# A change to a kernel

A Trainium2 kernel in Tile. Each change is traced through the code before it is run; then its result is given, and at the end why.

## The inputs

From the reference program:

~~~python
D_MODEL = 1024
BATCH = 1
SEQ = 1024
DEPTH = 1
CHUNK = 64
LEFT_CHUNKS = 8
BAND = (LEFT_CHUNKS + 1) * CHUNK
ATT_HEADS = 8
ATT_HEAD_DIM = 64
ATT_WIDTH = ATT_HEADS * ATT_HEAD_DIM
MAX_REL_DIST = 128
SGU_CHUNK = 128
SGU_GROUPS = 4
SGU_WIDTH = 512
SGU_GROUP_DIM = SGU_WIDTH // SGU_GROUPS
N_BRANCHES = 2
IN_WIDTH = 3 * ATT_WIDTH + 2 * SGU_WIDTH + N_BRANCHES * D_MODEL
D_FF = -(-(8 * D_MODEL) // (3 * 256)) * 256
EPS = 1e-6
kernel_name = "hybrid_chunk_attn_sgu_block"
_first_inputs = setup_inputs
_narrow_inputs = setup_inputs
~~~

The reference program's inputs, by name, type and shape:

~~~text
x: float32 [1, 1024, 1024]
norm_mix: float32 [1, 1024]
w_in: float32 [1, 1024, 4608]
att_rel_bias: float32 [1, 8, 257]
sgu_norm_gain: float32 [1, 512]
sgu_norm_bias: float32 [1, 512]
sgu_w: float32 [1, 4, 128, 128]
sgu_b: float32 [1, 4, 128]
w_br_att: float32 [1, 512, 1024]
w_br_sgu: float32 [1, 512, 1024]
b_gate: float32 [1, 2, 1024]
w_out: float32 [1, 1024, 1024]
norm_ffn: float32 [1, 1024]
w_ffn_in: float32 [1, 1024, 5632]
w_ffn_out: float32 [1, 2816, 1024]
norm_final: float32 [1024]
~~~

## The kernel

This version passes the check below.

~~~python
from contextlib import ExitStack
import numpy as np
import concourse.bass as bass
import concourse.tile as tile
from concourse import mybir
from concourse._compat import with_exitstack
from concourse.masks import make_identity
F32 = mybir.dt.float32
F32R = mybir.dt.float32r
AF = mybir.ActivationFunctionType
OP = mybir.AluOpType
P = 128
D = 1024
S = 1024
KB = D // P
HALF = 512
NT = S // P
HEADS = 8
DH = 64
PAIRS = HEADS // 2
BANDT = 5
GROUPS = 4
DFF = 2816
FB = DFF // P
CHUNKS = ((0, 8), (8, 14), (14, 18), (18, 22))
EPS = 1e-6
NEG = -1e30
GELU_A = 0.044715
GELU_C = 0.7978845608028654
@with_exitstack
def encoder_block(ctx: ExitStack, tc: tile.TileContext, xT, w_in, w_v, w_vs, w_att, w_sgu, w_out,
                  w_ffn_in, w_ffn_out, rel, sgu_wT, sgu_rows, sgu_b, vecs, out):
    nc = tc.nc
    PSUM = bass.MemoryType.PSUM
    const = ctx.enter_context(tc.tile_pool(name="const", bufs=1))
    slots = ctx.enter_context(tc.tile_pool(name="slots", bufs=36))
    wpool = ctx.enter_context(tc.tile_pool(name="wpool", bufs=2))
    tmps = ctx.enter_context(tc.tile_pool(name="tmps", bufs=5))
    small = ctx.enter_context(tc.tile_pool(name="small", bufs=4))
    dram = ctx.enter_context(tc.tile_pool(name="dram", bufs=1, space=bass.MemoryType.DRAM))
    mixer = ctx.enter_context(ExitStack())
    more = mixer.enter_context(tc.tile_pool(name="more", bufs=3))
    ps_d = ctx.enter_context(tc.tile_pool(name="ps_d", bufs=3, space=PSUM))
    banks = ctx.enter_context(ExitStack())
    ps_w = banks.enter_context(tc.tile_pool(name="ps_w", bufs=1, space=PSUM))
    ctx.enter_context(tc.manual_schedule())
    def slot(name, shape=(P, S), dt=F32, pool=slots):
        return pool.tile(list(shape), dt, name=name, tag="slot")
    def tmp(name, shape=(P, HALF), dt=F32):
        return tmps.tile(list(shape), dt, name=name, tag="tmp")
    psum = {"wide": ps_w, "dense": [ps_d], "n": 0}
    def dense_ps(name):
        pools = psum["dense"]
        psum["n"] += 1
        return pools[psum["n"] % len(pools)].tile([P, HALF], F32, name=name, tag="dense")
    def wide_ps(name, tag, shape=(P, S)):
        if psum["wide"] is None:
            return dense_ps(name)
        return psum["wide"].tile(list(shape), F32, name=name, tag=tag)
    units = []
    def block(name, src, cols, keep=None):
        units.append(dict(name=name, src=src, cols=cols, keep=keep))
        return units[-1]
    state = {"dma": 0, "split": 0}
    def two_slots(name, pool=slots):
        return [slot(f"{name}_{part}", dt=F32R, pool=pool) for part in ("hi", "lo")]
    def weight_parts(name, pool=wpool):
        return [pool.tile([P, D], F32R, name=f"{name}_{part}", tag=part) for part in ("hi", "lo")]
    def dma_to(n):
        while state["dma"] < min(n, len(units)):
            u = units[state["dma"]]
            u["raw"] = wpool.tile([P, u["cols"]], F32, name=u["name"] + "_raw", tag="raw")
            nc.sync.dma_start(u["raw"], u["src"])
            state["dma"] += 1
    def split_to(n):
        while state["split"] < min(n, len(units)):
            u = units[state["split"]]
            dma_to(state["split"] + 1)
            u["hi"], u["lo"] = (u["keep"] or weight_parts)(u["name"])
            u["hi"], u["lo"] = u["hi"][:, :u["cols"]], u["lo"][:, :u["cols"]]
            nc.scalar.copy(u["hi"], u["raw"])
            nc.gpsimd.tensor_tensor(out=u["lo"], in0=u["raw"], in1=u["hi"].bitcast(F32), op=OP.subtract)
            state["split"] += 1
    def begin(u):
        n = units.index(u)
        split_to(n + 1)
        dma_to(n + 3)
        split_to(n + 2)
    def split(dst, src, lo_engine=None):
        hi, lo = dst
        nc.scalar.copy(hi, src)
        (lo_engine or nc.gpsimd).tensor_tensor(out=lo, in0=src, in1=hi.bitcast(F32), op=OP.subtract)
    def passes(u, k, rhs):
        hi, lo = rhs
        wh, wl = u["hi"][:, k * P:(k + 1) * P], u["lo"][:, k * P:(k + 1) * P]
        return ((wh, hi), (wh, lo), (wl, hi))
    def half_unit(u, rhs, s, ps):
        kc = len(rhs)
        for k in range(kc):
            for i, (w, x) in enumerate(passes(u, k, rhs[k])):
                nc.tensor.matmul(ps, w, x[:, s], start=k == 0 and i == 0, stop=k == kc - 1 and i == 2)
                yield
    pending = []
    def late_ops(keep, n=None):
        while len(pending) > keep and n != 0:
            if next(pending[0], 0) == 0:
                pending.pop(0)
            elif n is not None:
                n -= 1
    def dense(u, rhs, evac):
        begin(u)
        for half in range(2):
            ps = dense_ps(f"{u['name']}_{half}")
            s = slice(half * HALF, (half + 1) * HALF)
            late_ops(1)
            yield from half_unit(u, rhs, s, ps)
            ops = evac(half, s, ps)
            if ops is not None:
                pending.append(ops)
    def drain(*gens):
        for g in gens:
            for _ in g:
                pass
    qw, kw, uw = {}, {}, {}
    for j in range(PAIRS):
        qw[j] = block(f"wq{j}", w_in[j], D)
        kw[j] = block(f"wk{j}", w_in[4 + j], D)
        if j == 0:
            vw = [block(f"wv{i}", w_v[i], D, keep=two_slots) for i in range(4)]
    for g in range(GROUPS):
        uw[g] = block(f"wu{g}", w_in[8 + g], D)
    gw = {}
    bw = {}
    for b, wb in enumerate((w_att, w_sgu)):
        for j in range(KB):
            gw[b, j] = block(f"wg{b}_{j}", w_in[12 + 8 * b + j], D)
            bw[b, j] = block(f"wb{b}_{j}", wb[j], HALF)
            if b == 0 and j == 1:
                vsw = [block(f"wvs{i}", w_vs[i], D, keep=lambda n, i=i: two_slots(n, late if i < 3 else more)) for i in range(4)]
    ow = [[block(f"wo{half}_{j}", w_out[j], D) for j in range(KB)] for half in range(2)]
    vec = const.tile([P, 40], F32, name="vec")
    nc.scalar.dma_start(vec, vecs)
    g_mix, g_ffn, g_fin, b_gate = vec[:, 0:8], vec[:, 8:16], vec[:, 16:24], vec[:, 24:40]
    ident = const.tile([P, P], F32, name="ident")
    make_identity(nc, ident)
    ones = const.tile([P, 1], F32, name="ones")
    nc.gpsimd.memset(ones, 1.0)
    minus_half = const.tile([P, NT], F32, name="minus_half")
    nc.gpsimd.memset(minus_half, -0.5)
    def inverse_rms(name, ss, n):
        a = small.tile([P, n], F32, name=name + "_a", tag="rms_a")
        y = small.tile([P, n], F32, name=name + "_y", tag="rms_y")
        t = small.tile([P, n], F32, name=name + "_t", tag="rms_t")
        nc.vector.tensor_scalar(a, ss, 1.0 / D, EPS, op0=OP.mult, op1=OP.add)
        return newton(y, a, t)
    def newton(y, a, t):
        nc.gpsimd.tensor_tensor(out=y, in0=a, in1=minus_half[:, :a.shape[1]], op=OP.pow)
        nc.vector.scalar_tensor_tensor(t, y, -0.5, y, op0=OP.mult, op1=OP.mult)
        nc.vector.tensor_tensor(out=t, in0=t, in1=a, op=OP.mult)
        nc.vector.scalar_tensor_tensor(y, t, 1.5, y, op0=OP.add, op1=OP.mult)
        return y
    def sum_features(name, acc, n, tag="v"):
        ps = wide_ps(name, tag, (P, HALF if tag == "v" else S))
        for i in range(n):
            nc.tensor.matmul(ps[:, i:i + 1], acc[:, i * P:(i + 1) * P], ones, start=True, stop=True)
        return ps[:, :n]
    def spread(cols, ps, n):
        for i in range(n):
            nc.tensor.transpose(ps[:, i * P:(i + 1) * P], cols[:, i:i + 1].to_broadcast([P, P]), ident)
    xg = []
    acc = slot("acc")
    def load_x(k):
        xk = slot(f"x{k}")
        nc.sync.dma_start(xk, xT[k * P:(k + 1) * P, :])
        hi, lo = slot(f"xh{k}", dt=F32R), slot(f"xl{k}", dt=F32R)
        xg.append((hi, lo))
        nc.scalar.activation(hi, xk, AF.Copy, scale=g_mix[:, k:k + 1])
        return xk
    def square_x(k, xk):
        hi, lo = xg[k]
        nc.vector.scalar_tensor_tensor(lo, xk, g_mix[:, k:k + 1], hi.bitcast(F32), op0=OP.mult, op1=OP.subtract)
        q = acc if k == 0 else slot(f"xq{k}")
        nc.scalar.activation(q, xk, AF.Square)
        if k:
            nc.vector.tensor_tensor(out=acc, in0=acc, in1=q, op=OP.add)
    def load_first(u, c0, c1):
        s = slice(c0, c1)
        if c0 == 0:
            for part in ("raw", "hi", "lo"):
                u[part] = wpool.tile([P, D], F32 if part == "raw" else F32R, name=u["name"] + part, tag=part)
        nc.sync.dma_start(u["raw"][:, s], u["src"][:, s])
        nc.scalar.copy(u["hi"][:, s], u["raw"][:, s])
        nc.gpsimd.tensor_tensor(out=u["lo"][:, s], in0=u["raw"][:, s], in1=u["hi"][:, s].bitcast(F32), op=OP.subtract)
    warm = small.tile([P, 1], F32, name="warm", tag="warm", bufs=1)
    nc.scalar.activation(warm, ones, AF.Square)
    x0 = load_x(0)
    load_first(qw[0], 0, 2 * P)
    load_first(kw[0], 0, 2 * P)
    square_x(0, x0)
    x1 = load_x(1)
    load_first(qw[0], 2 * P, D)
    load_first(kw[0], 2 * P, D)
    square_x(1, x1)
    state["dma"] = state["split"] = 2
    for k in range(2, KB):
        square_x(k, load_x(k))
        if k >= 6:
            split_to(k - 3)
    dma_to(6)
    split_to(6)
    first = [dense_ps("q0a"), dense_ps("q0b"), dense_ps("k0a"), wide_ps("k0b", "v", (P, HALF))]
    for k in range(KB):
        for i, u in enumerate((qw[0], kw[0])):
            for n, (w, x) in enumerate(passes(u, k, xg[k])):
                for half in range(2):
                    nc.tensor.matmul(first[2 * i + half], w, x[:, half * HALF:(half + 1) * HALF],
                                     start=k == 0 and n == 0, stop=k == KB - 1 and n == 2)
    ss = sum_features("ss1", acc, NT, "t")
    def project(ps, pieces, t):
        for k in range(KB):
            u, i = pieces[k // 2], k % 2
            wh, wl = (u[part][:, i * HALF:(i + 1) * HALF] for part in ("hi", "lo"))
            hi, lo = (x[:, t * P:(t + 1) * P] for x in xg[k])
            for n, (a, b) in enumerate(((hi, wh), (hi, wl), (lo, wh))):
                nc.tensor.matmul(ps, a, b, start=k == 0 and n == 0, stop=k == KB - 1 and n == 2)
                yield
    dma_to(6)
    split_to(6)
    v = [(slot(f"vh{i}", (P, 2, HALF), F32R), slot(f"vl{i}", (P, 2, HALF), F32R)) for i in range(NT // 2)]
    rstd = slot("rstd")
    rstd_tok = const.tile([P, NT], F32, name="rstd_tok")
    def head_operands(j):
        return {n: slot(f"{n}{j}", dt=F32R) for n in ("qa", "qb", "ka", "kb", "kl")}
    def q_evac(o):
        def evac(half, s, ps):
            t = tmp("qt")
            nc.vector.scalar_tensor_tensor(t, ps, DH ** -0.5, rstd[:, s], op0=OP.mult, op1=OP.mult)
            yield 1
            nc.scalar.copy(o["qa"][:DH, s], t[:DH])
            yield 1
            nc.scalar.copy(o["qb"][DH:, s], t[DH:])
            yield 1
            nc.gpsimd.tensor_tensor(out=o["qa"][DH:, s], in0=t[:DH], in1=o["qa"][:DH, s].bitcast(F32), op=OP.subtract)
            nc.gpsimd.tensor_tensor(out=o["qb"][:DH, s], in0=t[DH:], in1=o["qb"][DH:, s].bitcast(F32), op=OP.subtract)
        return evac
    def k_evac(o):
        def evac(half, s, ps):
            t = tmp("kt")
            nc.vector.tensor_tensor(out=t, in0=ps, in1=rstd[:, s], op=OP.mult)
            yield 1
            nc.scalar.copy(o["ka"][:DH, s], t[:DH])
            yield 1
            nc.scalar.copy(o["kb"][DH:, s], t[DH:])
            yield 1
            nc.vector.tensor_copy(o["ka"][DH:, s], o["ka"][:DH, s].bitcast(F32))
            yield 1
            nc.vector.tensor_copy(o["kb"][:DH, s], o["kb"][DH:, s].bitcast(F32))
            yield 1
            for n, r in (("ka", slice(0, DH)), ("kb", slice(DH, P))):
                nc.gpsimd.tensor_tensor(out=o["kl"][r, s], in0=t[r], in1=o[n][r, s].bitcast(F32), op=OP.subtract)
        return evac
    nc.vector.tensor_copy(rstd_tok, inverse_rms("rms1", ss, NT))
    qk = {0: head_operands(0)}
    for i in range(NT // 2):
        ps = wide_ps(f"v{i}", "st"[i % 2], (P, 2, HALF))
        for n in range(2):
            drain(project(ps[:, n], vw, 2 * i + n))
            if i == 0 and n == 0:
                ps2 = wide_ps("rstd1", "t")
                spread(rstd_tok, ps2, NT)
                nc.scalar.copy(rstd, ps2)
        if i:
            dma_to(6 + i)
            split_to(5 + i)
        if i == 0:
            for evac, tiles in ((q_evac(qk[0]), first[:2]), (k_evac(qk[0]), first[2:])):
                for half in range(2):
                    drain(evac(half, slice(half * HALF, (half + 1) * HALF), tiles[half]))
        for n in range(2):
            t = 2 * i + n
            hi, lo = (x[:, n] for x in v[i])
            nc.scalar.activation(hi, ps[:, n], AF.Copy, scale=rstd_tok[:, t:t + 1])
            nc.vector.scalar_tensor_tensor(lo, ps[:, n], rstd_tok[:, t:t + 1], hi.bitcast(F32),
                                           op0=OP.mult, op1=OP.subtract)
    att = [slot(f"att{j}", pool=more if j else slots) for j in range(PAIRS)]
    biases = {}
    band = BANDT * P
    def load_bias(h):
        b = apool.tile([P, band], F32, name=f"bias{h}", tag="bias", bufs=4)
        nc.sync.dma_start(b[:, 3 * P:], rel[h])
        nc.gpsimd.tensor_copy(b[:, :3 * P], b[:, 3 * P:3 * P + 1].to_broadcast([P, 3 * P]))
        nc.gpsimd.memset(b[DH:, :64], NEG)
        nc.gpsimd.memset(b[:DH, band - 64:], NEG)
        biases[h] = b
    steps = [(2 * j + n, (t + 4 * n) % NT) for j in range(PAIRS) for t in range(NT) for n in range(2)]
    live = {}
    def scores(i):
        h, t = steps[i]
        nb = min(t + 1, BANDT)
        w = nb * P
        k0 = (t + 1) * P - w
        o = qk[h // 2]
        q, k, r = ((o["qa"], o["ka"], slice(0, DH)), (o["qb"], o["kb"], slice(DH, P)))[h % 2]
        parts = 2 if nb == BANDT else 1
        c = w // parts
        ps = wide_ps(f"s{i}", "s", (P, 2, HALF))
        qs = slice(t * P, (t + 1) * P)
        for a in range(parts):
            ks = slice(k0 + a * c, k0 + (a + 1) * c)
            nc.tensor.matmul(ps[:, a, :c], q[:, qs], k[:, ks], start=True, stop=False)
            nc.tensor.matmul(ps[:, a, :c], q[r, qs], o["kl"][r, ks], start=False, stop=True)
        p = apool.tile([P, band], F32, name=f"p{i}", tag="p")
        low, tot, inv = (small.tile([P, 1], F32, name=f"{n}{i}", tag=n) for n in ("low", "tot", "inv"))
        bias = biases[h][:, band - w:]
        nc.vector.tensor_tensor_reduce(
            out=p[:, :w].rearrange("p (a c) -> p a c", a=parts), in0=ps[:, :parts, :c],
            in1=bias.rearrange("p (a c) -> p a c", a=parts), scale=-1.0, scalar=3e38,
            op0=OP.add, op1=OP.min, accum_out=low)
        live[i] = dict(p=p[:, :w], low=low, tot=tot, inv=inv, nb=nb)
    def exponents(i):
        e = live[i]
        nc.scalar.activation(e["p"], e["p"], AF.Exp, bias=e["low"], scale=-1.0, accum_out=e["tot"])
        nc.vector.reciprocal(e["inv"], e["tot"])
        nc.vector.tensor_scalar(e["p"], e["p"], e["inv"], None, op0=OP.mult)
    def turn(i):
        e = live[i]
        ps = wide_ps(f"t{i}", "t")
        for b in range(e["nb"]):
            nc.tensor.transpose(ps[:, b * P:(b + 1) * P], e["p"][:, b * P:(b + 1) * P], ident)
        w = e["nb"] * P
        hi, lo = (apool.tile([P, band], F32R, name=f"pt{n}{i}", tag=f"pt{n}") for n in "hl")
        nc.scalar.copy(hi[:, :w], ps[:, :w])
        nc.vector.tensor_tensor(out=lo[:, :w], in0=ps[:, :w], in1=hi[:, :w].bitcast(F32), op=OP.subtract)
        e["pt"] = (hi, lo)
    def values(i):
        h, t = steps[i]
        e = live.pop(i)
        hi, lo = e["pt"]
        ps = wide_ps(f"o{i}", "v", (P, HALF))[:DH, :P]
        nb = e["nb"]
        for b in range(nb):
            kt = t - nb + 1 + b
            vh, vl = (x[:, kt % 2, h * DH:(h + 1) * DH] for x in v[kt // 2])
            bs = slice(b * P, (b + 1) * P)
            for n, (x, y) in enumerate(((vh, hi), (vh, lo), (vl, hi))):
                nc.tensor.matmul(ps, x, y[:, bs], start=b == 0 and n == 0, stop=b == nb - 1 and n == 2)
        r = slice((h % 2) * DH, (h % 2) * DH + DH)
        nc.vector.tensor_copy(att[h // 2][r, t * P:(t + 1) * P], ps)
    def project_pair(j):
        qk[j] = head_operands(j)
        yield from dense(qw[j], xg, q_evac(qk[j]))
        yield from dense(kw[j], xg, k_evac(qk[j]))
    def gelu_ops(x):
        a = tmp("gelu")
        def cubic():
            nc.scalar.activation(a, x, AF.Square)
            yield 1
            nc.vector.tensor_scalar(a, a, GELU_A, 1.0, op0=OP.mult, op1=OP.add)
            yield 1
            nc.gpsimd.tensor_tensor(out=a, in0=a, in1=x, op=OP.mult)
            yield 1
        def rest(dst):
            nc.scalar.activation(a, a, AF.Tanh, scale=GELU_C)
            yield 1
            nc.vector.scalar_tensor_tensor(dst, a, 1.0, x, op0=OP.add, op1=OP.mult)
            yield 1
        return cubic, rest
    gu = []
    def project_u(g):
        gu.append(slot(f"gu{g}"))
        def evac(half, s, ps):
            x = tmp("ux")
            nc.vector.tensor_tensor(out=x, in0=ps, in1=rstd[:, s], op=OP.mult)
            yield 1
            cubic, rest = gelu_ops(x)
            yield from cubic()
            yield from rest(gu[g][:, s])
        yield from dense(uw[g], xg, evac)
    def take(gen, n):
        for _ in range(n):
            if next(gen, 0) == 0:
                return
    with tc.tile_pool(name="apool", bufs=2) as apool:
        load_bias(0)
        load_bias(1)
        filler = iter(())
        for i in range(len(steps) + 2):
            if i % (2 * NT) == 0 and i < len(steps):
                drain(filler)
                late_ops(0)
                j = i // (2 * NT) + 1
                filler = project_pair(j) if j < PAIRS else (x for g in range(GROUPS) for x in project_u(g))
            share = 8 if i < 2 or i >= len(steps) else 3 if j < PAIRS else 5
            if i < len(steps):
                if i % NT == 4 and j < PAIRS:
                    load_bias(2 * j + i // NT % 2)
                scores(i)
            take(filler, share)
            late_ops(0, 1)
            if 1 <= i <= len(steps):
                turn(i - 1)
            if i < len(steps):
                exponents(i)
            take(filler, share)
            late_ops(0, 1 if j < PAIRS else 2)
            if i >= 2:
                values(i - 2)
        drain(filler)
        late_ops(0)
    late = mixer.enter_context(tc.tile_pool(name="late", bufs=6))
    vh = []
    rows = slot("rows", (P, 2, HALF))
    nc.sync.dma_start(rows, sgu_rows.partition_broadcast(P))
    mix = slot("mix", (P, 2, GROUPS, P), pool=more)
    nc.sync.dma_start(mix[:, 0], sgu_wT)
    nc.sync.dma_start(mix[:, 1], sgu_b.partition_broadcast(P))
    for g in range(GROUPS):
        nc.gpsimd.affine_select(out=mix[:, 0, g], in_=mix[:, 0, g], pattern=[[1, P]], compare_op=OP.is_ge,
                                fill=0.0, base=0, channel_multiplier=-1)
    def gate_values():
        split_to(units.index(vsw[-1]) + 1)
        vh.extend(slot(f"vs{i}", (P, 2, HALF)) for i in range(NT // 2))
        agg = small.tile([P, NT, 2], F32, name="agg", tag="agg", bufs=1)
        scale = small.tile([P, NT], F32, name="lnr", tag="lnr", bufs=1)
        rest = {}
        def gelu_end(t):
            y = vh[t // 2][:, t % 2]
            drain(rest.pop(t)(y))
            stats = small.tile([P, 6], F32, name=f"stats{t}", tag="stats")
            nc.vector.bn_stats(stats, y)
            nc.vector.bn_aggr(agg[:, t], stats)
        def deviations(t0, n):
            a, s = (small.tile([P, n], F32, name=f"ln{x}{t0}", tag=f"ln{x}") for x in "as")
            r = scale[:, t0:t0 + n]
            nc.vector.tensor_scalar(a, agg[:, t0:t0 + n, 1], 0.25, EPS, op0=OP.mult, op1=OP.add)
            newton(r, a, s)
            nc.vector.tensor_scalar(r, r, 0.5, None, op0=OP.mult)
        def normalize(t):
            y = vh[t // 2][:, t % 2]
            nc.vector.scalar_tensor_tensor(y, y, agg[:, t, 0:1], rows[:, 0], op0=OP.subtract, op1=OP.mult)
            nc.vector.scalar_tensor_tensor(y, y, scale[:, t:t + 1], rows[:, 1], op0=OP.mult, op1=OP.add)
        for t in range(NT):
            ps = dense_ps(f"vs{t}")
            drain(project(ps, vsw, t))
            x = tmp("vsx")
            nc.scalar.activation(x, ps, AF.Copy, scale=rstd_tok[:, t:t + 1])
            cubic, rest[t] = gelu_ops(x)
            drain(cubic())
            if t:
                gelu_end(t - 1)
            if t == 4:
                deviations(0, 4)
            if t > 4:
                normalize(t - 5)
                after = units.index(vsw[-1]) + 1
                dma_to(after + t - 4)
                split_to(after + t - 5)
        normalize(3)
        yield 1
        gelu_end(NT - 1)
        yield 1
        deviations(4, 4)
        yield 1
        for t in range(4, NT):
            normalize(t)
            yield 1
    sgu = []
    def mix_positions(g):
        pair = two_slots(f"sgu{g}", late if g < 3 else more)
        sgu.append(pair)
        mp = wide_ps(f"mix{g}", "st"[g % 2], (P, NT, P))
        for t in range(NT):
            nc.tensor.matmul(mp[:, t], vh[t // 2][:, t % 2, g * P:(g + 1) * P], mix[:, 0, g], start=True, stop=True)
        for half in range(2):
            s = slice(half * HALF, (half + 1) * HALF)
            m = tmp("mixed")
            nc.vector.tensor_tensor(out=m.rearrange("p (n t) -> p n t", n=4), in0=mp[:, 4 * half:4 * half + 4],
                                    in1=mix[:, 1, g][:, None, :].to_broadcast([P, 4, P]), op=OP.add)
            nc.vector.scalar_tensor_tensor(m, m, 0.5, gu[g][:, s], op0=OP.mult, op1=OP.mult)
            split([d[:, s] for d in pair], m)
    attT = []
    for j in range(PAIRS):
        attT.append(two_slots(f"attT{j}"))
        split(attT[j], att[j], nc.vector)
    m0, merged = [], []
    def gate_evac(b, j, gate):
        def evac(half, s, ps):
            gate[half] = tmp("gate")
            nc.vector.tensor_tensor(out=gate[half], in0=ps, in1=rstd[:, s], op=OP.mult)
            nc.scalar.activation(gate[half], gate[half], AF.Sigmoid, bias=b_gate[:, 8 * b + j:8 * b + j + 1])
        return evac
    def branch_evac(b, j, gate):
        def evac(half, s, ps):
            if half == 0:
                m0.append(slot(f"m0_{j}")) if b == 0 else merged.append(two_slots(f"merged{j}"))
            if b == 0:
                nc.vector.tensor_tensor(out=m0[j][:, s], in0=ps, in1=gate[half], op=OP.mult)
                return
            m = tmp("merged")
            nc.vector.tensor_tensor(out=m, in0=ps, in1=gate[half], op=OP.mult)
            nc.gpsimd.tensor_tensor(out=m, in0=m, in1=m0[j][:, s], op=OP.add)
            split([d[:, s] for d in merged[j]], m, nc.vector)
        return evac
    ending = iter(())
    for b, rhs in enumerate((attT, sgu)):
        for j in range(KB):
            gate = {}
            for n, _ in enumerate(dense(gw[b, j], xg, gate_evac(b, j, gate))):
                if n % 6 == 5:
                    next(ending, 0)
            drain(dense(bw[b, j], rhs, branch_evac(b, j, gate)))
            if b == 0 and j == 1:
                ending = gate_values()
                next(ending)
            if b == 0 and 2 <= j < 2 + GROUPS:
                mix_positions(j - 2)
    mixer.close()
    banks.close()
    ps_f = ctx.enter_context(tc.tile_pool(name="ps_f", bufs=5, space=PSUM))
    psum.update(wide=None, dense=[ps_d] * 3 + [ps_f] * 5, n=-1)
    ffn = ctx.enter_context(ExitStack())
    fpool = ffn.enter_context(tc.tile_pool(name="fpool", bufs=2))
    def ftmp(name):
        return fpool.tile([P, HALF], F32, name=name, tag="ftmp", bufs=6)
    h = []
    h_dram = dram.tile([KB, P, S], F32, name="h_dram")
    act_dram = dram.tile([FB, P, S], F32, name="act_dram")
    halves = (slice(0, HALF), slice(HALF, S))
    def add_squares(acc, x, first, engine):
        if first:
            nc.scalar.activation(acc, x, AF.Square)
            return
        q = tmp("sq")[:, :x.shape[1]]
        nc.scalar.activation(q, x, AF.Square)
        engine.tensor_tensor(out=acc, in0=acc, in1=q, op=OP.add)
    def residual(j):
        if j < KB:
            h.append(slot(f"h{j}"))
            nc.sync.dma_start(h[j], xT[j * P:(j + 1) * P, :])
    def operand(name):
        return [[slot(f"{name}{part}{i}", (P, 2, HALF), F32R) for i in range(2)] for part in "hl"]
    def put(name, k, src, lo_engine):
        split([x[k // 2][:, k % 2] for x in right[name]], src, lo_engine)
    right = {}
    exact = [slot(f"exact{i}", (P, 2, HALF)) for i in range(KB // 2)]
    def normed(k, s, bc, dst):
        nc.vector.scalar_tensor_tensor(dst, h[k][:, s], g_ffn[:, k:k + 1], bc, op0=OP.mult, op1=OP.mult)
    AHEAD = 4
    order = [(p, f) for f in range(AHEAD) for p in "12"]
    for f in range(FB):
        order += [("5", f)] * (f == 0 or f >= AHEAD) + [("6", f), ("3", f), ("7", f)]
        if f + 1 < AHEAD:
            order += [("5", f + 1), ("4", f)]
        elif f + 1 < FB:
            order += [("1", f + 1), ("4", f), ("2", f + 1)]
        else:
            order += [("4", f)]
    moving = {"1": "b11", "2": "b21", "3": "b22", "4": "t4", "5": "t1", "6": "t2", "7": "t3"}
    raws, sums, parts, state_f = {}, {}, {}, {"next": 0}
    def load_pair(f, which=(0, 1)):
        if f < FB:
            if f in raws:
                pass
            elif f in (2, 3):
                raws[f] = [slot(f"f{n}{f}") for n in "gu"]
            else:
                pool = (fpool, wpool)[f % 2]
                raws[f] = [pool.tile([P, D], F32, name=f"f{n}{f}", tag="raw") for n in "gu"]
            for i in which:
                nc.sync.dma_start(raws[f][i], w_ffn_in[i * FB + f])
    def combine(name, op, x, y):
        t = fpool.tile([P, HALF], F32, name=name, tag="sum", bufs=3)
        nc.vector.tensor_tensor(out=t, in0=x, in1=y, op=op)
        return t
    def prepare_to(n):
        while state_f["next"] < min(n, len(order)):
            i = state_f["next"]
            p, f = order[i]
            if i % 2 == 0:
                parts[i // 2] = weight_parts(f"w{i}", (fpool, fpool, wpool, wpool)[i // 2 % 4])
            (g0, g1), (u0, u1) = ((x[:, :HALF], x[:, HALF:]) for x in raws[f])
            if p == "5":
                src = sums["s1"] = combine(f"s1_{f}", OP.add, u0, u1)
            elif p == "6":
                src = sums["s2"] = combine(f"s2_{f}", OP.subtract, sums["s1"], g0)
            elif p == "3":
                src = combine(f"s4_{f}", OP.subtract, g1, sums["s2"])
            elif p == "7":
                src = combine(f"s3_{f}", OP.subtract, g0, u0)
            else:
                src = {"1": g0, "2": g1, "4": u1}[p]
            c = slice(i % 2 * HALF, (i % 2 + 1) * HALF)
            split([x[:, c] for x in parts[i // 2]], src)
            if p == "4":
                load_pair({0: 4, 1: 5}.get(f, f + 2 if f > 3 else FB))
            state_f["next"] += 1
    acc = [ftmp("acc0"), ftmp("acc1")]
    residual(0)
    stream = [(half, j) for half in range(2) for j in range(KB)]
    begin(ow[0][0])
    for n, (half, j) in enumerate(stream):
        s = halves[half]
        if half == 0:
            residual(j + 1)
        ps = dense_ps(f"wo{half}_{j}")
        drain(half_unit(ow[half][j], merged, s, ps))
        if n + 1 < len(stream):
            begin(ow[stream[n + 1][0]][stream[n + 1][1]])
        if n == KB + 4:
            load_pair(0)
        if n == KB + 6:
            load_pair(1)
        if n >= KB + 5:
            prepare_to(n - KB - 4 + (n == KB + 7))
        if n == KB:
            cols = inverse_rms("rms2_0", sum_features("ss2_0", acc[0], 4), 4)
        if n == KB + 1:
            ps2 = dense_ps("bc2_0")
            spread(cols, ps2, 4)
            bc = ftmp("bc")
            nc.scalar.copy(bc, ps2)
        nc.vector.tensor_tensor(out=h[j][:, s], in0=h[j][:, s], in1=ps, op=OP.add)
        add_squares(acc[half], h[j][:, s], j == 0, nc.vector)
        if half == 1:
            nc.sync.dma_start(h_dram[j], h[j])
            for k in ((), (0,), (1, 2), (3, 4), (5, 6), (7,), (), ())[j]:
                if k % 4 == 0:
                    name = ("b11", "b21")[k // 4]
                    right[name] = operand(name)
                blk = exact[k // 2][:, k % 2]
                normed(k, halves[0], bc, blk)
                put(name, k % 4, blk, nc.vector)
    live = {}
    def product(i):
        p, f = order[i]
        e = live.setdefault(f, {})
        name, first = {"1": ("c1", True), "2": ("c1", False), "5": ("c3", True), "3": ("c3", False),
                       "6": ("c2", True), "7": ("c2", False), "4": ("c2", False)}[p]
        if first:
            e[name] = dense_ps(f"{name}_{f}")
        wh, wl = (x[:, i % 2 * HALF:(i % 2 + 1) * HALF] for x in parts[i // 2])
        for k in range(4):
            hi, lo = (x[k // 2][:, k % 2] for x in right[moving[p]])
            ws = slice(k * P, (k + 1) * P)
            for n, (w, x) in enumerate(((wh, hi), (wh, lo), (wl, hi))):
                nc.tensor.matmul(e[name], w[:, ws], x, start=first and k == 0 and n == 0,
                                 stop=k == 3 and n == 2, skip_group_check=True)
        if i % 2:
            del parts[i // 2]
    def store_act(f, half, x):
        nc.sync.dma_start(act_dram[f][:, halves[half]], x)
    def collect(i):
        p, f = order[i]
        e = live[f]
        if p == "1":
            if f < 2:
                e["sg"] = [ftmp(f"p1_{f}"), ftmp(f"g0_{f}")]
            else:
                t = slot(f"sg{f}", (P, 2, HALF))
                e["sg"] = [t[:, 0], t[:, 1]]
            nc.scalar.copy(e["sg"][0], e["c1"])
        elif p == "2":
            nc.scalar.activation(e["sg"][1], e["c1"], AF.Silu)
        elif p == "5":
            e["p15"] = ftmp(f"p15_{f}")
            nc.scalar.copy(e["p15"], e["c3"])
            nc.gpsimd.tensor_tensor(out=e["p15"], in0=e["p15"], in1=e["sg"][0], op=OP.add)
        elif p == "6":
            e["g"] = tmp(f"g{f}")
            nc.vector.tensor_tensor(out=e["g"], in0=e["c2"], in1=e["sg"][0], op=OP.add)
        elif p == "3":
            nc.vector.tensor_tensor(out=e["g"], in0=e["c3"], in1=e["g"], op=OP.add)
            nc.scalar.activation(e["g"], e["g"], AF.Silu)
        elif p == "7":
            u = tmp(f"u1_{f}")
            nc.vector.tensor_tensor(out=u, in0=e["c2"], in1=e["p15"], op=OP.add)
            nc.vector.tensor_tensor(out=u, in0=u, in1=e["g"], op=OP.mult)
            store_act(f, 1, u)
        else:
            u = tmp(f"u0_{f}")
            nc.vector.tensor_tensor(out=u, in0=e["c2"], in1=e["sg"][0], op=OP.add)
            nc.vector.tensor_tensor(out=u, in0=u, in1=e["sg"][1], op=OP.mult)
            store_act(f, 0, u)
            del live[f]
    b12, t12, b22 = [], [], []
    def at(tiles, k):
        return tiles[k // 2][:, k % 2]
    def fill(tiles, name):
        tiles.extend(slot(f"{name}{i}", (P, 2, HALF)) for i in range(2))
    def other_operands(bc):
        fill(b12, "b12")
        fill(t12, "t12")
        right["t1"] = operand("t1")
        for k in range(4):
            normed(k, halves[1], bc, at(b12, k))
            nc.vector.tensor_tensor(out=at(t12, k), in0=at(b12, k), in1=at(exact, k), op=OP.subtract)
            put("t1", k, at(t12, k), nc.vector if k % 2 else nc.gpsimd)
            yield 1
        fill(b22, "b22f")
        right["t2"] = operand("t2")
        for k in range(4):
            normed(4 + k, halves[1], bc, at(b22, k))
            nc.vector.tensor_tensor(out=at(t12, k), in0=at(b22, k), in1=at(t12, k), op=OP.subtract)
            put("t2", k, at(t12, k), nc.vector if k % 2 else nc.gpsimd)
            yield 1
        right["b22"] = operand("b22")
        for k in range(4):
            put("b22", k, at(b22, k), nc.vector if k % 2 else nc.gpsimd)
            yield 1
        for k in range(4):
            nc.vector.tensor_tensor(out=at(b12, k), in0=at(b22, k), in1=at(b12, k), op=OP.subtract)
            nc.vector.tensor_tensor(out=at(exact, 4 + k), in0=at(exact, 4 + k), in1=at(t12, k), op=OP.subtract)
            if k % 2:
                yield 1
        for name, tiles in (("t3", b12), ("t4", exact[2:])):
            right[name] = operand(name)
            for k in range(4):
                put(name, k, at(tiles, k), nc.vector if k % 2 else nc.gpsimd)
                yield 1
    others = iter(())
    last_pair = order.index(("4", FB - 2))
    for i in range(last_pair + 1):
        prepare_to(i + 4)
        product(i)
        collect(i)
        if i == 0:
            for n in range(2):
                load_pair(2, (n,))
                load_pair(3, (n,))
            cols = inverse_rms("rms2_1", sum_features("ss2_1", acc[1], 4), 4)
        if i == 1:
            bc = dense_ps("bc2_1")
            spread(cols, bc, 4)
            others = other_operands(bc)
        for _ in range(2):
            next(others, 0)
    last = len(CHUNKS) - 1
    def hi_lo_slot(name):
        t = slot(name, (P, 2, HALF), F32R)
        return t[:, 0], t[:, 1]
    fo = {}
    for c, (c0, c1) in enumerate(CHUNKS):
        for j in range(KB):
            fo[c, j] = block(f"fo{c}_{j}", w_ffn_out[j][:, c0 * P:c1 * P], (c1 - c0) * P,
                             keep=hi_lo_slot if c == last else None)
    act = {}
    staged = {}
    def stage_act(f):
        staged[f] = slot(f"stage{f}")
        nc.sync.dma_start(staged[f], act_dram[f])
    def split_act(f):
        act[f] = two_slots(f"act{f}")
        split(act[f], staged.pop(f), nc.vector if f % 2 else nc.gpsimd)
    for f in range(3):
        stage_act(f)
    plan = [((0,), (3,)), ((1, 2), (4, 5)), ((3, 4), (6, 7)), ((5, 6), ()), ((7,), ()), ((), ())]
    for i, (ready, coming) in zip(range(last_pair + 1, len(order)), plan):
        prepare_to(i + 5)
        product(i)
        collect(i)
        for n in range(2):
            if n < len(ready):
                split_act(ready[n])
            if n < len(coming):
                stage_act(coming[n])
        if order[i][0] == "3":
            split_to(units.index(fo[0, 0]) + 1)
    h = []
    def reload(j):
        if j < KB:
            h.append(slot(f"h_{j}"))
            nc.sync.dma_start(h[j], h_dram[j])
    reload(0)
    for c, (c0, c1) in enumerate(CHUNKS[:-1]):
        c2, c3 = CHUNKS[c + 1]
        for j in range(KB):
            if c == 0:
                reload(j + 1)
            if c2 + j - 1 in staged:
                split_act(c2 + j - 1)
            if c2 + j < c3:
                stage_act(c2 + j)
            def evac(half, s, ps):
                nc.vector.tensor_tensor(out=h[j][:, s], in0=h[j][:, s], in1=ps, op=OP.add)
            drain(dense(fo[c, j], [act[f] for f in range(c0, c1)], evac))
        for f in range(c0, c1):
            del act[f]
    c = last
    rhs = [act[f] for f in range(*CHUNKS[c])]
    acc = slot("acc3")
    begin(fo[c, 0])
    token_parts = ((0, 512), (512, 768), (768, 1024))
    squares = {}
    def finish(i):
        a, b = token_parts[i]
        s = slice(a, b)
        n = (b - a) // P
        ps = wide_ps(f"ss3_{i}", "v")
        for t in range(n):
            ts = slice(t * P, (t + 1) * P)
            nc.tensor.matmul(ps[:, t:t + 1], acc[:, s][:, ts], ones, start=True, stop=False)
            nc.tensor.matmul(ps[:, t:t + 1], squares[i][:, ts], ones, start=False, stop=True)
        cols = inverse_rms(f"rms3_{i}", ps[:, :n], n)
        yield 1
        ps = dense_ps(f"bc3_{i}")[:, :b - a]
        spread(cols, ps, n)
        rstd = tmp(f"rstd3_{i}")[:, :b - a]
        nc.scalar.copy(rstd, ps)
        yield 1
        for j in range(KB):
            pool = j % 3 == 2
            (nc.gpsimd if pool else nc.vector).tensor_tensor(
                out=y[:, j, s], in0=y[:, j, s], in1=rstd if pool else ps, op=OP.mult)
            if j in (2, 5, 7):
                j0 = {2: 0, 5: 3, 7: 6}[j]
                rows = out[j0 * P:(j + 1) * P, s]
                nc.sync.dma_start(rows.rearrange("(k p) t -> p k t", p=P), y[:, j0:j + 1, s])
            yield 1
    ffn.close()
    ypool = ctx.enter_context(tc.tile_pool(name="ypool", bufs=1))
    y = ypool.tile([P, KB, S], F32, name="y", tag="y")
    end = iter(())
    for i, (a, b) in enumerate(token_parts):
        s = slice(a, b)
        for j in range(KB):
            ps = dense_ps(f"last{i}_{j}")[:, :b - a]
            drain(half_unit(fo[c, j], rhs, s, ps))
            if i == 0 and j + 1 < KB:
                begin(fo[c, j + 1])
            nc.vector.tensor_tensor(out=h[j][:, s], in0=h[j][:, s], in1=ps, op=OP.add)
            if 1 < j:
                nc.vector.tensor_tensor(out=acc[:, s], in0=acc[:, s], in1=squares[i], op=OP.add)
            squares[i] = tmp(f"sq3_{i}_{j}")[:, :b - a] if j else acc[:, s]
            nc.scalar.activation(squares[i], h[j][:, s], AF.Square)
            nc.scalar.activation(y[:, j, s], h[j][:, s], AF.Copy, scale=g_fin[:, j:j + 1])
            if i:
                take(end, {2: 1, 4: 2, 5: 2, 6: 2}.get(j, 0))
        drain(end)
        end = finish(i)
    drain(end)
def _blocks(w):
    k, n = w.shape[0] // P, w.shape[1] // P
    return np.ascontiguousarray(w.reshape(k, P, n, P).transpose(2, 1, 0, 3).reshape(n, P, k * P))
def _pieces(w):
    return np.ascontiguousarray(w.reshape(4, 2, P, HALF).transpose(0, 2, 1, 3).reshape(4, P, 2 * HALF))
def kernel(**inputs):
    import concourse.bacc as _bacc
    from concourse.bass_utils import run_bass_kernel_spmd as _run
    a = {n: np.asarray(v) for n, v in inputs.items()}
    w_in = a["w_in"][0]
    far = np.clip(P + np.arange(P)[:, None] - np.arange(2 * P)[None, :], -P, P) + P
    arrays = {
        "xT": a["x"][0].T,
        "w_in": _blocks(np.concatenate([w_in[:, :1024], w_in[:, 1536:2048], w_in[:, 2560:]], axis=1)),
        "w_v": _pieces(w_in[:, 1024:1536]),
        "w_vs": _pieces(w_in[:, 2048:2560]),
        "w_att": _blocks(a["w_br_att"][0]),
        "w_sgu": _blocks(a["w_br_sgu"][0]),
        "w_out": _blocks(a["w_out"][0]),
        "w_ffn_in": _blocks(a["w_ffn_in"][0]),
        "w_ffn_out": _blocks(a["w_ffn_out"][0]),
        "rel": a["att_rel_bias"][0][:, far],
        "sgu_wT": a["sgu_w"][0].transpose(2, 0, 1),
        "sgu_rows": np.concatenate([a["sgu_norm_gain"], a["sgu_norm_bias"]], axis=0),
        "sgu_b": a["sgu_b"][0],
        "vecs": np.concatenate([a["norm_mix"][0].reshape(KB, P).T, a["norm_ffn"][0].reshape(KB, P).T,
                                a["norm_final"].reshape(KB, P).T, a["b_gate"][0].reshape(2 * KB, P).T], axis=1),
    }
    arrays = {f"in_{n}": np.ascontiguousarray(v) for n, v in arrays.items()}
    nc = _bacc.Bacc("TRN2", target_bir_lowering=False, num_devices=1, dynamic_dma_scratch_size=1024)
    aps = {n[3:]: nc.dram_tensor(n, v.shape, mybir.dt.from_np(v.dtype), kind="ExternalInput").ap()
           for n, v in arrays.items()}
    out = nc.dram_tensor("out", (D, S), F32, kind="ExternalOutput").ap()
    with tile.TileContext(nc) as tc:
        encoder_block(tc, out=out, **aps)
    r = _run(nc, [arrays], core_ids=[0])
    return np.ascontiguousarray(np.asarray(r.results[0]["out"]).T)[None]
~~~

## The check

Each version is built for the chip and then run in the instruction-level simulator with its race detector on. The run must end, and the outputs must be finite and agree with the reference within bounds. A version can fail by a data race, a semaphore race, a deadlock, NaN or inf, wrong values, a read of memory that it has not written, or a refusal by the build. The simulator fills memory that was never written with NaN and refuses most reads of bytes that still belong to an earlier tile. Tile gives a tile its slot at its first write; tiles of one tag take their slots in the order in which the code first writes them, while other ready work may be reordered; a deadlock over slots is found when the kernel is built.

## Change 1, to the kernel above

~~~diff
--- before.py
+++ after.py
@@ -496,9 +496,12 @@
             if b == 0:
                 nc.vector.tensor_tensor(out=m0[j][:, s], in0=ps, in1=gate[half], op=OP.mult)
                 return
+            last = j == KB - 1
+            if last and half:
+                split_to(units.index(ow[0][1]) + 1)
             m = tmp("merged")
             nc.vector.tensor_tensor(out=m, in0=ps, in1=gate[half], op=OP.mult)
-            nc.gpsimd.tensor_tensor(out=m, in0=m, in1=m0[j][:, s], op=OP.add)
+            (nc.vector if last else nc.gpsimd).tensor_tensor(out=m, in0=m, in1=m0[j][:, s], op=OP.add)
             split([d[:, s] for d in merged[j]], m, nc.vector)
         return evac
     ending = iter(())
@@ -732,8 +735,7 @@
             bc = dense_ps("bc2_1")
             spread(cols, bc, 4)
             others = other_operands(bc)
-        for _ in range(2):
-            next(others, 0)
+        take(others, (0, 1, 1, 1, 2, 1, 2)[i] if i < 7 else 2)
     last = len(CHUNKS) - 1
     def hi_lo_slot(name):
         t = slot(name, (P, 2, HALF), F32R)
~~~

### Trace

1. Hunks in order.
   - `branch_evac`, b == 1: adds a local `last`. At j = 7, half 1 it calls `split_to(units.index(ow[0][1]) + 1)`, touching the wpool tags "hi"/"lo" (2 slots each).
   - Same function: at j = 7 the add `m + m0[j]` moves from gpsimd to vector, on a "tmp" tile and `m0[7]`.
   - FFN loop: two `next(others, 0)` per trip become `take(others, (0, 1, 1, 1, 2, 1, 2)[i] if i < 7 else 2)`. This paces the writes of b12, t12, b22f and of `right["t1"]`, "t2", "b22", "t3", "t4".

2. Does the early split overwrite weights still in use? Let n be the index of `bw[1, 7]`; `ow[0][0]` is n+1 and `ow[0][1]` is n+2. `begin` ran `split_to(n + 1)`, `dma_to(n + 3)`, `split_to(n + 2)`, so ow00 is split and the raw of ow01 is already requested. The new call splits ow01 alone. Its hi/lo take the slots of `bw[1, 7]`. `evac` is called after `yield from half_unit(...)`, and at half 1 both halves' 12-matmul groups have been written, so every reader precedes the new first write. Tile supplies the wait on TensorE.

3. Could that wait close a cycle? The scalar copy of ow01 waits for the `bw[1, 7]` matmuls. Those need sgu operands and a PSUM slot, all from instructions placed earlier. Nothing they need sits behind the copy. Afterwards `begin(ow[0][0])` finds its splits done and issues only the raw of ow02, into the slot of ow00's raw, whose two readers were written earlier. `begin(ow[0][1])` then splits ow02 into ow00's slots after `half_unit(ow[half][j], ...)`. The rotation holds.

4. The moved add: `m` and `m0[7][:, s]` are fp32 in SBUF, both [128, 512] from partition 0, which is legal on VectorE. `m` is written just before on vector, and Tile tracks that dependency. `last` is local to `evac`, so the later `last = len(CHUNKS) - 1` does not collide. `take` is defined before the apool block, and `ow` before `branch_evac` runs.

5. Pacing of `others`. Counting resumptions of `other_operands`:
   - t1, k = 0..3: resumptions 1 to 4.
   - t2: 5 to 8.
   - b22: 9 to 12.
   - The subtract loop yields only at k = 1 and 3: 13, 14.
   - t3: 15 to 18.
   - t4: 19 to 22.

6. Consumers, from `order` with AHEAD = 4: i = 0..7 are passes "1" and "2" for f = 0..3. Then ("5",0) = 8, ("6",0) = 9, ("3",0) = 10, ("7",0) = 11, ("5",1) = 12, ("4",0) = 13. `moving` maps 5→t1, 6→t2, 3→b22, 7→t3, 4→t4. `product(i)` comes before `take` in a trip, so it sees only the total through trip i−1.

7. Totals after each trip, new code: i=0: 0; 1: 1; 2: 2; 3: 3; 4: 5; 5: 6; 6: 8; 7: 10; 8: 12; 9: 14; 10: 16; 11: 18; 12: 20. The old code had 2i, so 20 after trip 10 and 24 after trip 12.
   - product(8), t1 needs 4, has 10: covered.
   - product(9), t2 needs 8, has 12: covered.
   - product(10), b22 needs 12, has 14: covered.
   - product(11), t3 needs 18, has 16: short by two.
   - product(13), t4 needs 22, has 20: short by two.

8. What is missing at product(11)? Resumption 15 runs `right[name] = operand(name)` and puts k = 0; 16 puts k = 1. Both fill `x[0][:, 0]` and `x[0][:, 1]`, the first tile of hi and lo. The dict key exists, so no KeyError arises. The product loop runs `for k in range(4)` and reads `x[k // 2][:, k % 2]`; at k = 2 this is `t3h1[:, 0]` and `t3l1[:, 0]`. Their writer, `put("t3", 2, ...)`, comes in trip 11's `take`, after the product. Neither tile has had a first write, so neither holds a slot.

9. Could scheduling rescue it? Dependencies follow the order in which the code writes accesses; a write issued later is no source for an earlier read, and `manual_schedule` is in force. The prepared weights and `c2` bank do not alter this. The fault is certain. product(13) repeats it with `t4h1`/`t4l1`.

10. Weighing: the mixer-end changes close on matmul order and legal operands. The FFN pacing leaves matmuls of pass "7", f = 0, reading two operand tiles before any write. It is met on every schedule, ahead of any numeric comparison. The forecast is a read of memory never written.

Verdict before the run: it reads memory that it has not written, or goes out of bounds (chance of passing: 3 in 100).

### Result

The version read memory that it had not written, or went out of bounds.

~~~text
RuntimeError: Attempt to read data for sbuf tensor t3h1_6594 (id: 943) accessed memory that's potentially conflicting with
  - b22f0_6433 (line 48, id: 916)
~~~

## Trying a fix

Steps 7 and 8 found this fault: `t3h1` is the second hi tile of `right["t3"]`, read by product(11) before resumption 17 writes it; the other named tile is `b22f0`. By trip 10 the repair must supply 18 resumptions instead of 16, and by trip 12, 22 instead of 20.

~~~diff
--- before.py
+++ after.py
@@ -736,5 +736,5 @@
             spread(cols, bc, 4)
             others = other_operands(bc)
-        take(others, (0, 1, 1, 1, 2, 1, 2)[i] if i < 7 else 2)
+        take(others, (0, 1, 1, 1, 2, 1, 2)[i] if i < 7 else 3)
     last = len(CHUNKS) - 1
     def hi_lo_slot(name):
~~~

Totals after trips 7 to 11 become 11, 14, 17, 20 and all 22, so t3 is whole before product(11) and t4 before product(13); t1, t2 and b22 stay covered. Slot demand peaks near 34 of 36, since `h`, `b22f`, `t12` and `b12` end in earlier code. The bank of `bc` is reused only at trip 22. The mixer hunks remain a small risk. Chance of passing: 93 in 100.

The patched version passed the check.

The run confirms the cure in the simulator; the patched version was not run on a chip. The forecast's "Slot demand peaks near 34 of 36" is false: late in the `w_out` loop, before trip 0, the tiles in use (`merged` 16, `h` 8, `exact` 4, `b11` and `b21` 8) make 36, the full count. Product(11) needs 18 resumptions and finds 20. From trip 7 on a trip makes three resumptions instead of two; the pacing of trips 0 to 6 is kept. No run tested either mixer hunk alone.

## Why change 1 failed

The rule comes from the code: Tile orders a read behind writes placed before it, so an operand's writer has to be issued before the product. Two resumptions a trip gave 20 before product(11) and asked for 24 before product(13), which protected both.

A chip would be harmed, by the code: nothing writes or waits for t3 blocks 2 and 3 before those matmuls, so they multiply foreign bytes (not run).

The trace in hindsight. Steps 5 to 8 hold and decided the case. Step 7's later shortfall, t4 at product(13) with 20 of 22, is not reached by the failing run; the patched version lacks it, since all 22 are done in trip 11. It also leaves the early `split_to` and the vector add in place, and no fault of theirs showed in the simulator. Step 10's "memory never written" holds for the tile; the message adds that its bytes may conflict with an earlier tile.

To carry over. When a change re-paces a generator that builds operands beside a consumer loop, total its resumptions up to each product, minding whether the product precedes the `take` in a trip, and compare with the resumption that writes the last block read.
